# A change to a kernel

A Trainium2 kernel in raw Bass. Each change is traced through the code before it is run; then its result is given, and at the end why.

## The inputs

From the reference program:

~~~python
D_MODEL = 1024
BATCH = 1
SEQ = 256
DEPTH = 2
CTX_LEN = 256
GRID_W = 64
N_HEADS = 8
N_KV_HEADS = 2
HEAD_DIM = 64
ATTN_W = N_HEADS * HEAD_DIM
KV_W = N_KV_HEADS * HEAD_DIM
CONV_W = D_MODEL - ATTN_W
MIX_W = ATTN_W + CONV_W
IN_W = ATTN_W + 2 * KV_W + 2 * CONV_W
CONV_K = 31
D_FF = 2816
N_EXPERTS = 8
TOP_K = 2
Q_BLOCK = 128
ROPE_THETA = 10000.0
EPS = 1e-6
kernel_name = "hybrid_attn_conformer_moe_prefix_dit"
_drawn_inputs = setup_inputs
def setup_inputs(seed: int = 0) -> dict:
    key = jax.random.key(seed)
    ks = jax.random.split(key, 32)
    f32 = jnp.float32
    n_dense = (DEPTH + 1) // 2
    n_moe = DEPTH // 2
    def nrm(k, shape, scale):
        return jax.random.normal(k, shape, f32) * scale
    return dict(
        x=nrm(ks[0], (BATCH, SEQ, D_MODEL), 1.0),
        c=nrm(ks[1], (BATCH, D_MODEL), 1.0),
        ctx=nrm(ks[2], (BATCH, CTX_LEN, D_MODEL), 1.0),
        c_ctx=nrm(ks[3], (D_MODEL,), 1.0),
        w_ada=nrm(ks[4], (DEPTH, D_MODEL, 6 * D_MODEL), D_MODEL ** -0.5),
        b_ada=nrm(ks[5], (DEPTH, 6 * D_MODEL), 0.01),
        norm1_g=1.0 + nrm(ks[6], (DEPTH, D_MODEL), 0.01),
        w_in=nrm(ks[7], (DEPTH, D_MODEL, IN_W), D_MODEL ** -0.5),
        q_norm_g=1.0 + nrm(ks[8], (DEPTH, HEAD_DIM), 0.01),
        k_norm_g=1.0 + nrm(ks[9], (DEPTH, HEAD_DIM), 0.01),
        dw_w=nrm(ks[10], (DEPTH, CONV_K, CONV_W), CONV_K ** -0.5),
        dw_b=nrm(ks[11], (DEPTH, CONV_W), 0.01),
        conv_ln_g=1.0 + nrm(ks[12], (DEPTH, CONV_W), 0.01),
        conv_ln_b=nrm(ks[13], (DEPTH, CONV_W), 0.01),
        w_out=nrm(ks[14], (DEPTH, MIX_W, D_MODEL), MIX_W ** -0.5),
        norm2_g=1.0 + nrm(ks[15], (DEPTH, D_MODEL), 0.01),
        ffn_w1=nrm(ks[16], (n_dense, D_MODEL, D_FF), D_MODEL ** -0.5),
        ffn_w3=nrm(ks[17], (n_dense, D_MODEL, D_FF), D_MODEL ** -0.5),
        ffn_w2=nrm(ks[18], (n_dense, D_FF, D_MODEL), D_FF ** -0.5),
        router_w=nrm(ks[19], (n_moe, D_MODEL, N_EXPERTS), D_MODEL ** -0.5),
        router_b=nrm(ks[20], (n_moe, N_EXPERTS), 0.01),
        exp_w1=nrm(ks[21], (n_moe, N_EXPERTS, D_MODEL, D_FF), D_MODEL ** -0.5),
        exp_w3=nrm(ks[22], (n_moe, N_EXPERTS, D_MODEL, D_FF), D_MODEL ** -0.5),
        exp_w2=nrm(ks[23], (n_moe, N_EXPERTS, D_FF, D_MODEL), D_FF ** -0.5),
        final_g=1.0 + nrm(ks[24], (D_MODEL,), 0.01),
    )
def setup_inputs(seed=0):
    import zlib
    import numpy as np
    out = dict(_drawn_inputs(seed))
    spreads = {}
    factors = {'norm1_g': 8.0,
     'q_norm_g': 8.0,
     'k_norm_g': 8.0,
     'dw_b': 8.0,
     'conv_ln_g': 4.259,
     'conv_ln_b': 5.171,
     'router_b': 30.343,
     'final_g': 32.361,
     'norm2_g': 3.202}
    for name, (base, spread) in spreads.items():
        noise = np.random.default_rng([zlib.crc32(name.encode()), seed]).standard_normal(out[name].shape)
        drawn = base * np.exp(spread * noise) if base else spread * noise
        out[name] = __import__('jax').numpy.asarray(drawn.astype(out[name].dtype))
    for name, factor in factors.items():
        out[name] = (out[name] * factor).astype(out[name].dtype)
    return out
~~~

## The kernel

This version passes the check below. Parts that the changes do not touch are left out, as marked.

~~~python
from contextlib import ExitStack
import concourse.bass as bass
from concourse import mybir
ALU = mybir.AluOpType
ACT = mybir.ActivationFunctionType
F32 = mybir.dt.float32
F32R = mybir.dt.float32r
AX = mybir.AxisListType.X
P = 128
D = 1024
KT = D // P
S = 256
TT = 2 * S
HD = 64
NQ = 512
NC = 4
INW = 1792
TAPS = 31
PAD = TAPS // 2
FF = 2816
NF = FF // P
NE = 8
EPS = 1e-6
BLOCK = 32
BLOCKS = 3
C = BLOCK * BLOCKS
ROUNDS = -(-S // C)
BIG = 1000.0
SLOTS = 5
SLOT = 2 * 3 * D
OFF = [s * SLOT for s in range(SLOTS)]
TAIL = OFF[4] + SLOT
RING = TAIL + 3 * D
MOE0 = 56
STAGE = SLOTS - 1
LN_MEAN = [[7, 8, 9, 10], [1, 1, 1, 1]]
LN_SUB = [12, 2]
LN_VAR = [15, 6]
TAPS_AT_UNIT = [[7, 8], [8, 9], [9, 9], [8, 9]]
TAPS_AT_HEAD = [10, 11, 8, 11, 7, 0]
TAPS_AT_PAIR = 6
IN_TILES = 14
V_TILE = 8
MOD_TURNS = [(0, 0), (0, 1), (0, 2), (1, 1), (1, 2), (1, 0)]
MOD_PIECES = [(l, b, n) for l, b in MOD_TURNS for n in ([0, 3, 1, 2] if (l, b) == (1, 0) else range(4))]
QK_ORDER = [4, 0, 1, 2, 3]
TILE_ORDER = [list(range(IN_TILES)), [0, 1, 2, 3, 8, 4, 5, 6, 7, 9, 10, 11, 12, 13]]
LAYER = IN_TILES + KT
DIAGONALS = [(0, k) for k in range(TAPS)] + [(1, k) for k in range(TAPS - 3, TAPS)]
UNIT_DONE_AT = [[2, 4, 6, 8], [2, 4, 7, 9]]
UNIT = 2048
RING_AT = [(3, 0), (3, 1), (3, 2), (4, 0), (4, 1), (4, 2), (2, 2), (2, 0), (2, 1), (0, 0), (0, 1), (0, 2),
           (1, 0), (1, 1), (1, 2), (5, 0)]
UNITS_HELD = len(RING_AT)
CH = 3
WIDTH = [1024, 1024, 768]
NG = NE * CH
ROW_UNITS = [w // 256 for w in WIDTH]
SMALL = [1, 3, 5, 7]
LARGE = [i for i in range(NE) if i not in SMALL]
RANK_OF_POSITION = [0] + [1 + (SMALL + LARGE[1:]).index(i) for i in range(1, NE)]
BLOCKS_OF = [2 if i in SMALL else BLOCKS for i in range(NE)]
BLOCK_ORDER = [[1, 0] if i in SMALL else [0, 1, 2] for i in range(NE)]
# ... lines 64 to 70 stand in the diff
SELECTS = len(GATHERS) + 1
def unit_at(v):
    s, third = RING_AT[v % UNITS_HELD]
    return OFF[0] + s * SLOT + third * UNIT
def unit_numbers():
    h, y, n = {}, {}, 0
    for g in range(NG + 1):
        if g < NG:
            for p in range(KT // 2):
                for m in range(2):
                    h[g, p, m] = n
                    n += 1
        if g:
            for u in range(ROW_UNITS[(g - 1) % CH]):
                y[g - 1, u] = n
                n += 1
    return h, y, n
H_UNIT, Y_UNIT, UNITS = unit_numbers()
def slots(i):
    return BLOCK * BLOCKS_OF[i]
def first_row(i):
    return sum(slots(p) for p in range(i))
def before(i, r, small, large):
    each = [small if p in SMALL else large for p in range(NE)]
    return r * sum(each) + sum(each[:i])
def before_group(g, r, small, large):
    return before(g // CH, r, CH * small, CH * large) + (g % CH) * (small if g // CH in SMALL else large)
CONSTS = ["ident", "mean_d", "mean_head", "mean_conv", "rot", "halves", "before", "ones"]
SEL = 8
FIRST = SEL + 2 * P
COS = SEL + len(CONSTS) * P
SIN = COS + S
IOTA = SIN + S
REV = IOTA + ROUNDS * C
KEY = REV + NE
RANK = KEY + NE
CAP = RANK + NE
LINE = CAP + NE
NCONST = LINE + NE
def backbone(nc, t, out):
    with ExitStack() as ctx:
        def sb(name, cols, rows=P):
            return ctx.enter_context(nc.sbuf_tensor(name, [rows, cols], F32))
        def sem(name):
            return ctx.enter_context(nc.semaphore(name))
        def view(name, cols, base, at):
            return nc.alloc_sbuf_tensor_at(name, [P, cols], F32R, offset=base + 4 * at)
        ring = sb("weight_ring", RING)
        ring_base = nc.sbuf_base - 4 * RING
        slot_r = [view(f"slot_halves_{i}", SLOT, ring_base, OFF[i]) for i in range(SLOTS)]
        tail_r = view("tail_halves", RING - TAIL, ring_base, TAIL)
        xT_base = nc.sbuf_base
        xT = sb("xT", KT * TT)
        hT_base = nc.sbuf_base
        hT = sb("hT", KT * TT)
        hT_r = view("hT_halves", KT * TT, hT_base, 0)
        scr_base = nc.sbuf_base
        scr = sb("scratch", 8192)
        scr_r = view("scratch_halves", 8192, scr_base, 0)
        con_base = nc.sbuf_base
        con = sb("constants", NCONST)
        vec1 = sb("vec1", 112)
        vec2 = sb("vec2", 60)
        dwt = sb("conv_weights", 248)
        rows = scr[:, 0:4 * P]
# ... lines 136 to 153 left out
        bank = [ctx.enter_context(nc.psum_tensor(f"bank{i}", [P, 512], F32)) for i in range(8)]
# ... lines 155 to 157 left out
        def const(name):
            i = SEL + CONSTS.index(name) * P
# ... lines 160 to 178 left out
        held = nc.alloc_sbuf_tensor_at("gathered", [P, 3 * 2048], F32, offset=xT_base + 4 * 2048)
# ... lines 180 to 196 left out
        def chunk_width(g):
            return WIDTH[g % CH] // 2
        def turned(g):
            return turned_at[g == NG - 1]
# ... lines 201 to 235 left out
        tok_mm, tok_ready, lg_mm, dm_ready, ed_ready, mask_ready, pos_mm, pos_ready = (
            sem(n) for n in ["tok_mm", "tok_ready", "lg_mm", "dm_ready", "ed_ready", "mask_ready",
# ... lines 238 to 240 left out
        sel_ready, gather_mm, gathered, row_mm, row_copied = (
            sem(n) for n in ["sel_ready", "gather_mm", "gathered", "row_mm", "row_copied"])
# ... lines 243 to 272 left out
        def ada(l, b, n, s):
            F[l]["ada"][b, n] = fill([(KT, 512, 0, k_major(t["w_ada"][l], 512 * (4 * b + n), 512 * (4 * b + n + 1)))],
                                     (mod_mm, MOD_PIECES.index((l, b, n)) + 1), s)
# ... lines 276 to 347 left out
               [tail_r[:, i * TT:(i + 1) * TT] for i in range(6)]
        def piece(h, halves=False):
            n, half = divmod(h, 2)
            return slot(F[0]["w13"][n // 2], KT, 256, half * KT * 256, halves)[:, :, (n % 2) * P:(n % 2 + 1) * P]
        def f2_row(n, halves=False):
            return slot(F[0]["w2"][n // 2], 2, D, 0, halves)[:, n % 2, :]
        def piece_count(h):
            return h + 1 if h < 4 else KT + h + 1
        def h_count(k):
            return 5 + k
        def second_count(n, a):
            return KT + 2 * NF + 2 * n + 1 + a
        def mixer_tile(g, halves=False):
            l, i = divmod(g, LAYER)
            if i >= IN_TILES:
                j = i - IN_TILES
                return slot(F[l]["wo"][j // 4], KT, 512, 0, halves)[:, :, j % 4 * P:(j % 4 + 1) * P]
            w = TILE_ORDER[l][i]
            if w < V_TILE:
                c, half = divmod(w, 2)
                u = slot(F[l]["u"][c // 2], 2 * KT, 256, 0, halves)
                return u[:, half * KT:(half + 1) * KT, c % 2 * P:(c % 2 + 1) * P]
            at = 640 if w == V_TILE else 128 * QK_ORDER[w - V_TILE - 1]
            return slot(F[l]["qkv"], KT, 768, 0, halves)[:, :, at:at + P]
        def mixer_hi(g):
            l, i = divmod(g, LAYER)
            if l == 0:
                if i < IN_TILES:
                    s_, at = [(0, 4096), (0, 5120), (2, 5120)][i % 3]
                else:
                    s_, at = [(0, 4096), (0, 5120), (2, 4096), (2, 5120)][(i - IN_TILES) % 4]
            elif i < IN_TILES:
                if i == 4:
                    s_, at = 1, 2048
                else:
                    s_, at = [(2, 4096), (2, 5120), (3, 4096), (3, 5120)][(i if i < 4 else i - 1) % 4]
            else:
                j = i - IN_TILES
                s_, at = [(2, 0), (2, 1024), (2, 2048), (2, 3072), (1, 4096), (1, 5120), (0, 4096), (0, 5120)][j]
            return slot_r[s_][:, at:at + KT * P].rearrange("p (k n) -> p k n", k=KT)
        def pairs(l):
            u = [(c, qt, 0, 0) for c in range(NC) for qt in range(2)]
            if l == 0:
                u += [(c, qt, 2, 1) for c in range(NC) for qt in range(2)]
            return u
        def query_column(pair):
            c, qt, _, sg = pair
            return 8 * c + 2 * (2 * sg + qt)
        def tap_order(l):
            if l == 0:
                order = [0] * 15 + [0, 1] * 15 + [1, 2] * 15 + [2, 3] * 15 + [3] * 15
            else:
                order = [1] * 20 + [1, 2] * 7 + [2] * 3 + [2, 3] * 20 + [3] * 10
            done, steps = [0] * NC, []
            before = {}
            for n, c in enumerate(order):
                steps.append((c, done[c] + 1, before.get(c)))
                before[c] = n + 1
                done[c] += 1
            assert done == ([0, TAPS - 4, TAPS - 1, TAPS - 1] if l else [TAPS - 1] * NC)
            return steps
        TAP_STEPS = [4 * (TAPS - 1), 3 * (TAPS - 1) - 3]
        DIAG_AT_TILE = 5
        DIAG_AT_HEAD = [4, 4, 3, 2, 1, 0, 0]
        segs = [[0, 1], [0]]
# ... lines 413 to 424 stand in the diff
            return r * sum(each) + sum(each[:i])
        pv = posm[:, 0:2 * NE].rearrange("p (e n) -> p e n", n=2)
        cv = comb[:, 0:2 * NE].rearrange("p (e n) -> p e n", n=2)
        placed, gate_last = (att[:, a:a + n].rearrange("p (e n) -> p e n", n=2) for a, n in ((16, 2 * NE), (32, 2)))
        of_position = scr[:, 7424:7488].rearrange("p (i e) -> p i e", e=NE)
        parts = scr[:, 7488:7616]
        key, rank, held_by, at_position, over, slots_by, line_by = (att[:, 40 + i * NE:48 + i * NE] for i in range(7))
        def rounds(eng, body, end):
            assert ROUNDS == 3
            body(0)
            eng.wait_ge(most_ready, 1)
            n = eng.value_load(most[0:1, 0:1], min_val=0, max_val=S)
            with eng.If(n > C):
                end(0, False)
                body(1)
                end(1, False)
                body(2)
                end(2, True)
            with eng.Else():
                end(0, True)
        block = ctx.enter_context(nc.Block())
        @block.sync
        def _(sp):
            sp.dma_start(xtok[:, 0:2, :], t["x"][0].rearrange("(n p) d -> p n d", p=P)).then_inc(x_in, 16)
            sp.dma_start(xtok[:, 2:4, :], t["ctx"][0].rearrange("(n p) d -> p n d", p=P)).then_inc(ctx_in, 16)
            for n, (parts, free) in enumerate(fills):
                if n >= SLOTS:
                    sp.wait_ge(*freed[n])
                for dst, src in parts:
                    sp.dma_start(dst, src).then_inc(filled[slot_of[n]], 16)
                if n == F[0]["qkv"]:
                    sp.dma_start(con[:, FIRST:], t["constants"][:, FIRST:]).then_inc(rest_in, 16)
                if n == F[0]["wo"][1]:
                    sp.dma_start(rw[:, :].rearrange("p (k e) -> p k e", k=KT),
                                 t["router_w"][0].rearrange("(k p) e -> p k e", p=P)).then_inc(vec_in, 16)
                    sp.dma_start(rb[:, :], t["router_b"][0:1, :].to_broadcast([P, NE])).then_inc(vec_in, 16)
            def load(v, dst, src):
                if v >= UNITS_HELD:
                    sp.wait_ge(unit_done, v - UNITS_HELD + 1)
                elif v < 7:
                    sp.wait_ge(mx_mm, 2 * IN_TILES)
                else:
                    sp.wait_ge(L[1]["wo_mm"], 4 if v < 11 else KT)
                sp.dma_start(dst, src).then_inc(unit_in[v % UNITS_HELD], 16)
            def expert_weights(r):
                expert = {}
                def of_expert(name, e):
                    return t[name][0, e] if e == 0 else t[name][0, bass.ds(expert[e], 1)].rearrange("a k n -> (a k) n")
                def first(g):
                    e, j = divmod(g, CH)
                    w = WIDTH[j]
                    if e and j == 0:
                        sp.wait_ge(most_ready, 1)
                        expert[e] = sp.value_load(expert_at[0:1, e:e + 1], min_val=0, max_val=NE - 1)
                    for p in range(KT // 2):
                        for m, name in enumerate(["exp_w3", "exp_w1"]):
                            v = UNITS * r + H_UNIT[g, p, m]
                            load(v, unit(v, w), of_expert(name, e).rearrange("(k p) n -> p k n", p=P)[
                                :, 2 * p:2 * p + 2, j * 1024:j * 1024 + w])
                def second(g):
                    e, j = divmod(g, CH)
                    for u in range(ROW_UNITS[j]):
                        v = UNITS * r + Y_UNIT[g, u]
                        f0 = j * 1024 + u * 256
                        load(v, unit(v, D), of_expert("exp_w2", e)[f0:f0 + 256, :].rearrange("(q p) n -> p q n", p=P))
                for g in range(NG):
# ... lines 491 to 493 left out
                second(NG - 1)
# ... lines 495 to 504 left out
        def _(pe):
# ... lines 506 to 545 left out
            def modulate(l, b, n):
                turn = MOD_TURNS.index((l, b))
                if n == 0:
                    pe.wait_ge(mod_row, turn + 3)
# ... lines 550 to 556 left out
            def turn_modulation(l, b):
                turn = MOD_TURNS.index((l, b))
                pe.wait_ge(mod_row, turn + 4)
                pe.wait_ge(mod_done, turn)
                for n in range(4):
                    i = pe.transpose(bank[7][:, n * P:(n + 1) * P], mrow[turn % 2][:, n * P:(n + 1) * P], ident)
# ... lines 563 to 918 left out
            def landed_unit(v):
                pe.wait_ge(unit_in[v % UNITS_HELD], unit_base[v % UNITS_HELD] + 16 * (v // UNITS_HELD + 1))
            def gather(r, turn, i_, ps):
                pe.wait_ge(sel_ready, SELECTS * r + turn + 1)
                cols = C * len(GATHERS[turn])
                for c in range(FILL_ROWS[turn]):
                    k = FILL_ROWS[turn] * i_ + c
                    if r + turn == 0:
                        pe.wait_ge(tok_ready, 2 if k < KT // 2 else 4)
                    for n in range(2):
                        i = mm(ps[:, c * cols:(c + 1) * cols], h2_rows[:, n, k * P:(k + 1) * P], sel_at[turn][n],
                               start=(n == 0), stop=(n == 1))
                i.then_inc(gather_mm, 1)
            def residual_rows(pr):
                half, n = divmod(pr, 2)
                for c in range(4):
                    i = pe.transpose(bank[ROW_BANK[pr + 1]][:, c * P:(c + 1) * P], xv[:, 4 * half + c, n * P:(n + 1) * P], ident)
                i.then_inc(row_mm, 1)
            def gate_rows():
                for half in range(2):
                    for c in range(4):
                        i = mm(bank[ROW_BANK[0]][HD * half:HD * half + HD, c * P:(c + 1) * P],
                               mods[1][:, 40 + 4 * half + c, 0:1].to_broadcast([P, HD]), ident, start=True, stop=True)
                i.then_inc(row_mm, 1)
            def slots_of_tokens(r, ps):
                pe.wait_ge(sel_ready, SELECTS * (r + 1))
                for n in range(2):
                    i = pe.transpose(ps[:, n * P:(n + 1) * P], sel_last[n], ident)
                i.then_inc(gather_mm, 1)
            def scatter(n):
                for half in range(2):
                    part = slice(HD * half, HD * half + HD)
                    mm(bank[SCATTER_BANK[2 * n + half]][:, :], to_token[part, n, :], rows_01[part, :],
                       start=True, stop=True).then_inc(scatter_mm, 1)
            def second_unit(r, g, u):
                e, j = divmod(g, CH)
                cw = chunk_width(g)
                at01, at2 = turned(g)
                v = UNITS * r + Y_UNIT[g, u]
                w2 = unit(v, D)
                if u == 0:
                    pe.wait_ge(a_t01, NG * r + g + 1)
                    if e not in SMALL:
                        pe.wait_ge(a_t2, before_group(g, r, 0, 1) + 1)
                    if j == 0 and NE * r + e:
                        pe.wait_ge(yt_ready, before(e, r, 1, 2))
                landed_unit(v)
                first, last = j == 0 and u == 0, j == CH - 1 and u == ROW_UNITS[j] - 1
                def at(tile):
                    return divmod(tile, cw // P)
                for i_ in range(2):
                    a, q = at(2 * u + i_)
                    for half in range(2):
                        for b in range(2):
                            c0 = q * P + b * HD + a * BLOCK
                            quarter = slice((2 * half + b) * BLOCK, (2 * half + b + 1) * BLOCK)
                            i = mm(bank[6][quarter, :], at01[:, c0:c0 + BLOCK], w2[:, i_, half * 512:(half + 1) * 512],
                                   start=(first and i_ == 0), stop=(last and i_ == 1))
                    if i_ == 0 and e not in SMALL:
                        for half in range(2):
                            for i2 in range(2):
                                a2, q2 = at(2 * u + i2)
                                c0 = q2 * HD + a2 * BLOCK
                                quarter = slice((2 * half + i2) * BLOCK, (2 * half + i2 + 1) * BLOCK)
# ... lines 983 to 989 stand in the diff
                    pe.wait_ge(a_tok, before_group(g, r, 2, 3) + 2)
                    for q in range(nq):
                        i = pe.transpose(s01[:, q * P:(q + 1) * P], act_01[:, q * P:(q + 1) * P], ident)
                    i.then_inc(a_mm, 1)
                    if g // CH not in SMALL:
                        pe.wait_ge(a_tok, before_group(g, r, 2, 3) + 3)
                        for q in range(nq):
                            i = pe.transpose(s2[:, q * HD:(q + 1) * HD], act_2[:, q * P:(q + 1) * P], ident[0:HD, 0:HD])
                        i.then_inc(a_mm, 1)
                def pair(g, p):
                    e = g // CH
                    cw = chunk_width(g)
                    v3, v1 = UNITS * r + H_UNIT[g, p, 0], UNITS * r + H_UNIT[g, p, 1]
                    w3, w1 = unit(v3, 2 * cw), unit(v1, 2 * cw)
                    landed_unit(v3)
                    landed_unit(v1)
                    for kk in range(2):
                        k = 2 * p + kk
                        for b in BLOCK_ORDER[e]:
                            ps = sums(g, b)
                            last = b == BLOCK_ORDER[e][-1]
                            for job in range(4):
                                w = w1 if (job < 2) == (b == 1) else w3
                                a = job % 2
                                i = mm(ps[BLOCK * job:BLOCK * (job + 1), 0:cw], gathered_block(e, k, b),
                                       w[:, kk, a * cw:(a + 1) * cw], start=(k == 0), stop=(k == KT - 1))
                                if kk == 1 and last and a == 1:
# ... lines 1017 to 1030 stand in the diff
                    if g == 1 and r == 0:
                        pe.wait_ge(pos_ready, 2)
                    if g == ROW_STEP + 1 and r == 0:
                        pe.wait_ge(row_copied, 5)
                    if g == NG - 1:
                        pe.wait_ge(gathered, FILLS * (r + 1))
# ... lines 1037 to 1043 stand in the diff
                            if p == 0:
                                pe.wait_ge(L[1]["x1"], KT)
                                gate_rows()
                            else:
                                pe.wait_ge(row_copied, p)
                            residual_rows(p)
                        for turn_, k in fills_at(g, p):
                            if p == 1 and (g - 1) // CH not in SMALL:
                                pe.wait_ge(a_t2, before_group(g - 1, r, 0, 1) + 1)
                            if p >= 2:
                                pe.wait_ge(gathered, fill_of(turn_, k - 1, r))
                            gather(r, turn_, k, fill_sums(g, p))
                        if g == NG - 2 and p == 2:
                            slots_of_tokens(r, sums(g - 1, 2))
                    if g:
                        for u in range(ROW_UNITS[(g - 1) % CH]):
# ... lines 1060 to 1066 stand in the diff
                for n in range(2):
                    scatter(n)
            rounds(pe, experts, last_scatter)
        @block.gpsimd
        def _(pool):
            def rows_fetched(r):
                pool.wait_ge(row_index, r + 1)
                pool.wait_ge(row_kept, kept_before(NE - 1, r))
                for i in range(4):
                    pool.indirect_dma_start(chosen[i], None, rows_kept[:, :],
                                            bass.IndirectOffsetOnAxis(ap=row_at[:, i:i + 1], axis=0)
                                            ).then_inc(row_back, 16)
            rounds(pool, rows_fetched, lambda r, last: None)
        @block.scalar
        def _(act):
            act.dma_start(con[:, 0:FIRST], t["constants"][:, 0:FIRST]).then_inc(const_in, 16)
            act.dma_start(crows[0:8, :], t["c"].rearrange("b (a p) -> (b a) p", p=P)).then_inc(c_in, 16)
            act.dma_start(crows[8:16, :], t["c_ctx"].rearrange("(a p) -> a p", p=P)).then_inc(c_in, 16)
            act.dma_start(rows[0:48, 0:P], t["b_ada"][0].rearrange("(a p) -> a p", p=P)).then_inc(rows_in, 16)
            act.dma_start(rows[48:96, 0:P], t["b_ada"][1].rearrange("(a p) -> a p", p=P)).then_inc(rows_in, 16)
            at = 0
            for name, n in [("norm1_g", 16), ("norm2_g", 16), ("dw_b", 8), ("conv_ln_g", 8), ("conv_ln_b", 8)]:
                act.dma_start(rows[at:at + n, P:2 * P],
                              t[name].rearrange("l (a p) -> (l a) p", p=P)).then_inc(rows_in, 16)
                at += n
            for i, name in enumerate(["q_norm_g", "k_norm_g"]):
                for h in range(2):
                    act.dma_start(rows[at + 2 * i:at + 2 * i + 2, P + h * HD:P + (h + 1) * HD],
                                  t[name]).then_inc(rows_in, 16)
            for l in range(2):
                act.dma_start(rows[0:TAPS * NC, (2 + l) * P:(3 + l) * P],
                              t["dw_w"][l].rearrange("k (a p) -> (k a) p", p=P)).then_inc(rows_in, 16)
            f = act.activation
            def root_table(i):
                f(spare[0:1, i:i + 1], eps[0:1, 0:1], ACT.Sqrt)
            def norm_root(number, T, done, ps=bank[4]):
                act.wait_ge(norm_mm, number)
                f(rstd[0:T // 4, 0:P], ps[0:T // 4, 0:P], ACT.Sqrt, bias=eps[0:T // 4, 0:1]).then_inc(done, 1)
            def root(dst, bank_, T, stat, n, done):
                act.wait_ge(stat, n)
                f(dst[:, 0:T], bank_[:, 0:T], ACT.Sqrt, bias=eps[:, 0:1]).then_inc(done, 1)
            act.wait_ge(eps_ready, 1)
            act.wait_ge(vec_ready, 1)
            for v in range(2):
                f(silu_cv[:, :, v], vec1[:, 96 + 8 * v:104 + 8 * v], ACT.Silu).then_inc(silu_ready, 1)
            root_table(0)
            for c in range(0, KT, 2):
                act.wait_ge(xt_mm, c + 1)
                f(xv[:, c, :], bank[c][:, :], ACT.Copy).then_inc(xt_even, 1)
            def first_rows(n):
                act.wait_ge(mod_mm, n + 1)
                f(mrow0[n], bank[[2, 3, 6, 0][n]][:, :], ACT.Copy).then_inc(mod_row, 1)
            def modulation_rows(l, b):
                turn = MOD_TURNS.index((l, b))
                act.wait_ge(mod_mm, 4 * turn + 4)
                if turn >= 3:
                    act.wait_ge(mod_t, turn - 1)
                f(mrow[turn % 2], bank[6][:, :], ACT.Copy).then_inc(mod_row, 1)
            def mixer_halves(l, i):
                if l == 0 and i < IN_TILES:
                    if i >= 3:
                        act.wait_ge(mx_mm, i - 2)
                elif l == 0:
                    act.wait_ge(mx_mm, IN_TILES)
                    act.wait_ge(mod_t, 5)
# ... lines 1132 to 1384 left out
                        act.wait_ge(f_mm, 2 * n + 1)
                        f(aT[n], bank[n % 2][:, :], ACT.Silu).then_inc(f_silu, 1)
                        if 0 < n < NF - 1:
                            piece_halves(2 * n + 2)
                            piece_halves(2 * n + 3)
                    for n in range(2, NF):
                        second_halves(n)
                        if n in (19, 20):
                            mixer_halves(1, 2 * n - 38)
                            mixer_halves(1, 2 * n - 37)
                        if n == 21:
                            mixer_halves(1, 4)
            act.wait_ge(lg_mm, 1)
            f(lgT[1], bank[4][32:32 + NE, 0:P], ACT.Copy).then_inc(lg_ready, 1)
            for b in range(4):
                act.wait_ge(tok_mm, b + 1)
                f(h2_rows[:, b % 2, (b // 2) * 512:(b // 2 + 1) * 512], bank[b][:, :], ACT.Copy).then_inc(tok_ready, 1)
            act.wait_ge(dm_ready, 1)
            f(rt[:, 122:124], rt[:, 120:122], ACT.Exp).then_inc(ed_ready, 1)
            def rows_kept_of(e, r):
                if r:
                    act.wait_ge(row_back, 64 * r)
                for z, (rows_, b, n) in enumerate([(rows_01, 0, HD), (rows_2, 2, BLOCK)][:BLOCKS_OF[e] - 1]):
                    act.wait_ge(yt_ready, before(e, r, 1, 2) + z + 1)
                    for half in range(2):
                        at = first_row(e) + b * BLOCK
                        act.dma_start(rows_kept[at:at + n, half * 512:(half + 1) * 512],
                                      rows_[HD * half:HD * half + n, :]).then_inc(row_kept, 16)
            def experts(r):
                def gathered_rows(turn, i_, ps):
                    act.wait_ge(gather_mm, fill_of(turn, i_ + 1, r))
                    m, ks = len(GATHERS[turn]), FILL_ROWS[turn]
                    at = PLACE[GATHERS[turn][0]] * KT * C
                    to = held[:, at:at + m * KT * C].rearrange("p (b k t) -> p k b t", b=m, k=KT)
                    f(to[:, ks * i_:ks * i_ + ks, :, :], ps[:, 0:ks * m * C].rearrange("p (k b t) -> p k b t", k=ks, b=m),
                      ACT.Copy).then_inc(gathered, 1)
                def gated(g):
                    cw = chunk_width(g)
                    e = g // CH
                    act.wait_ge(a_mm, before_group(g, r, 1, 2))
                    for n, b in enumerate(BLOCK_ORDER[e]):
                        if n < BLOCKS_OF[e] - 1:
                            act.wait_ge(h_done, before_group(g, r, 1, 2) + n + 1)
                        else:
                            act.wait_ge(unit_done, UNITS * r + H_UNIT[g, KT // 2 - 1, 1] + 1)
                        part = slice(0, HD) if b == 1 else slice(HD, P)
                        f(act_rows(b)[:, 0:cw], sums(g, b)[part, 0:cw], ACT.Silu).then_inc(a_silu, 1)
                def first_turned(g):
                    cw = chunk_width(g)
                    act.wait_ge(a_mm, before_group(g, r, 1, 2) + 1)
                    f(turned(g)[0][:, 0:cw], sums(g, 0)[:, 0:cw], ACT.Copy).then_inc(a_t01, 1)
                def rows_shifted(e):
                    act.wait_ge(unit_done, UNITS * r + Y_UNIT[CH * e + CH - 1, ROW_UNITS[CH - 1] - 1] + 1)
                    if (NE - 1) * r + e:
                        act.wait_ge(row_kept, kept_before(e, r))
                    for half in range(2):
                        f(rows_2[HD * half:HD * half + BLOCK, :],
                          bank[7][HD * half + BLOCK:HD * half + HD, :], ACT.Copy).then_inc(y_shift, 1)
                if r:
                    act.wait_ge(row_added, 4 * r)
                    act.wait_ge(scatter_mm, 4 * r)
                for i_ in range(4):
                    gathered_rows(0, i_, bank[FIRST_FILL_BANK[i_]])
                for g in range(NG):
# ... lines 1449 to 1456 stand in the diff
                        for turn_, k in fills_at(g, p):
                            gathered_rows(turn_, k, fill_sums(g, p))
                    if g == NG - 2:
# ... lines 1460 to 1465 stand in the diff
                    act.wait_ge(gather_mm, FILLS * (r + 1))
                    act.dma_start(final_b, t["final_g"].rearrange("(a d) -> a d", a=1).to_broadcast([P, D])
                                  ).then_inc(final_in, 16)
                    root_table(4 + r)
                    act.wait_ge(row_added, 4 * (r + 1))
                    for i_ in range(4):
                        n, half = divmod(i_, 2)
                        act.wait_ge(scatter_added, 4 * r + i_ + 1)
                        f(hT[:, i_ * 512:(i_ + 1) * 512], ftok[:, n, half, :], ACT.Square,
                          accum_out=att[:, 2 * n + half:2 * n + half + 1]).then_inc(sqf, 1)
                    for n in range(2):
                        act.wait_ge(sumf, n + 1)
                        f(att[:, 6 + n:7 + n], att[:, 4 + n:5 + n], ACT.Sqrt, bias=eps[:, 0:1],
                          scale=1 / D).then_inc(rootf, 1)
            rounds(act, experts, last_rows)
        @block.vector
        def _(dve):
            chain = [0]
            def link(ins):
                chain[0] += 1
                ins.then_inc(dve_chain, 1)
                dve.wait_ge(dve_chain, chain[0])
            ts, tt, stt = dve.tensor_scalar, dve.tensor_tensor, dve.scalar_tensor_tensor
            link(dve.memset(silu_c[:, :], 0.0))
            dve.memset(eps[:, :], EPS).then_inc(eps_ready, 1)
            dve.wait_ge(vec_mm, 1)
            dve.tensor_copy(vec1[:, 96:112], bank[7][:, 0:16]).then_inc(vec_ready, 1)
            for c in range(1, KT, 2):
                dve.wait_ge(xt_mm, c + 1)
                dve.tensor_copy(xv[:, c, :], bank[c][:, :]).then_inc(xt_odd, 1)
            dve.memset(ypad[:, :, :, 0:PAD], 0.0)
            link(dve.memset(ypad[:, :, :, PAD + S:], 0.0))
            def norm_invert(number, T):
                dve.reciprocal(rstd[0:T // 4, 0:P], rstd[0:T // 4, 0:P]).then_inc(norm_inv, 1)
                dve.wait_ge(norm_spread, number)
            def scale(c, T, done):
                tt(hv[:, c, 0:T], xv[:, c, 0:T], bank[5][:, 0:T], ALU.mult).then_inc(done, 1)
            def residual(ps, l, c, gate, sg, done):
                x = xv[:, c, sg * S:(sg + 1) * S]
                stt(out=x, in0=ps[:, sg * S:(sg + 1) * S], scalar=mods[l][:, gate + c, sg:sg + 1],
                    in1=x, op0=ALU.mult, op1=ALU.add).then_inc(done, 1)
            def mixer_rest(l, i):
                g = LAYER * l + i
                dve.wait_ge(mx_hi, g + 1)
                tt(mixer_tile(g, True), mixer_tile(g), mixer_hi(g).bitcast(F32), ALU.subtract).then_inc(mx_lo, 1)
            def x_rest(l, k):
                dve.wait_ge(hx_hi, 2 * KT * l + k + 1)
                T = S if l and k >= KT else TT
                hi = (x_hi if k < KT else mix_hi)[l][k % KT]
                tt(x_lo[k % KT][:, 0:T], hv[:, k % KT, 0:T], hi.bitcast(F32), ALU.subtract).then_inc(hx_lo, 1)
            def piece_rest(h):
                dve.wait_ge(hi_ready, piece_count(h))
                tt(piece(h, True), piece(h), piece_head(h).bitcast(F32), ALU.subtract).then_inc(lo_ready, 1)
            def second_rest(n):
                dve.wait_ge(hi_ready, second_count(n, 0))
                tt(f2_row(n, True), f2_row(n), f2_hi[n % 2].bitcast(F32), ALU.subtract).then_inc(lo_ready, 1)
                dve.wait_ge(hi_ready, second_count(n, 1))
                tt(a_lo[n], aT[n], a_hi[n % 2].bitcast(F32), ALU.subtract).then_inc(lo_ready, 1)
            def modulation(l, b):
                turn = MOD_TURNS.index((l, b))
                dve.wait_ge(mod_t, turn + 1)
                lo = 16 * b
                bias = vec1[:, l * 48 + lo:l * 48 + lo + 16].rearrange("p (m v) -> p m v", v=1).to_broadcast([P, 16, 2])
                ps = bank[7][:, :].rearrange("p (m q) -> p m q", q=32)[:, :, 0:2]
# ... lines 1530 to 1538 left out
                dve.wait_ge(mod_done, turn + 1)
# ... lines 1540 to 1855 left out
            def rows_scaled(e, r):
                dve.wait_ge(unit_done, UNITS * r + Y_UNIT[CH * e + CH - 1, ROW_UNITS[CH - 1] - 1] + 1)
# ... lines 1858 to 1914 left out
            def experts(r):
# ... lines 1916 to 1918 left out
                def select(turn):
                    if turn < 2 and r:
                        dve.wait_ge(gather_mm, fill_of(3, KT, r - 1))
                    elif turn == 2:
                        dve.wait_ge(gather_mm, fill_of(1, 4, r))
                        if r == 0:
                            dve.wait_ge(row_mm, 5)
                    elif turn == 3:
                        dve.wait_ge(gather_mm, fill_of(2, 4, r))
                    for n in range(2):
                        to = sel_at[turn][n]
                        for i_, e in enumerate(GATHERS[turn]):
                            at = (placed if turn else pv)[:, e, n:n + 1]
# ... lines 1932 to 1941 left out
                def gated(g):
                    cw = chunk_width(g)
                    for n, b in enumerate(BLOCK_ORDER[g // CH]):
# ... lines 1945 to 1952 left out
                def rows_copied():
                    dve.wait_ge(row_mm, 1)
                    dve.tensor_copy(gate_b, bank[ROW_BANK[0]][:, :]).then_inc(row_copied, 1)
                    for pr in range(4):
                        half, n = divmod(pr, 2)
                        dve.wait_ge(row_mm, pr + 2)
                        dve.tensor_copy(ftok[:, n, half, :], bank[ROW_BANK[pr + 1]][:, :]).then_inc(row_copied, 1)
# ... lines 1960 to 1967 left out
                for g in range(NG):
                    e, j = divmod(g, CH)
                    if e and j == 1:
                        rows_scaled(e - 1, r)
                    if g and (g - 1) // CH not in SMALL:
# ... lines 1973 to 1983 left out
                    elif g == NG - 1:
# ... lines 1985 to 2013 left out
            rounds(dve, experts, last_rows)
# ... lines 2015 to 2059 left out
~~~

## The check

Each version is built for the chip and then run in the instruction-level simulator with its race detector on. The run must end, and the outputs must be finite and agree with the reference within bounds. A version can fail by a data race, a semaphore race, a deadlock, NaN or inf, wrong values, a read of memory that it has not written, or a refusal by the build. The simulator fills memory that was never written with NaN and refuses most reads of bytes that still belong to an earlier tile. The race detector takes semaphore waits and drains, with what follows from them, as order. Queue order serves between TensorE's matmuls and transposes, except in the row-tile case below; on another engine it does not order a compute instruction's write after an earlier compute instruction's read, whatever the distance. It also counts as data races, when nothing orders them, two engines on one PSUM bank and 32-partition quadrant, reads included; two matmuls from different row tiles of one tiling mode into one bank and quadrant; and two Pool instructions in which different Q7 cores both read or both write the same 16 partitions, the cores being counted from each operand's start partition. A wait on an engine's compute instruction covers its earlier compute instructions. Most reads of SBUF or PSUM bytes last written under another tensor's name are refused, padding included.

## Change 1, to the kernel above

~~~diff
--- before.py
+++ after.py
@@ -64,7 +64,7 @@
 PLACE = [3, 4, 5, 6, 1, 2, 3, 0]
 GATHERS = [(0,), (1,), (2, 3), (7, 4, 5, 6)]
 FILL_ROWS = [2, 2, 2, 1]
-FILL_STEPS = [None, [(1, 0), (1, 1), (2, 0), (2, 1)], [(4, 0), (4, 1), (5, 0), (5, 1)],
+FILL_STEPS = [None, None, [(4, 0), (4, 1), (5, 0), (5, 1)],
               [(g, p) for g in (10, 11) for p in range(4)]]
 FIRST_FILL = [0, 4, 8, 12]
 FILLS = 21
@@ -413,12 +413,13 @@
         def fill_of(turn, i, r):
             return FILLS * r + FIRST_FILL[turn] + i
         def fills_at(g, spot):
-            return [(turn, FILL_STEPS[turn].index((g, spot))) for turn in (1, 2, 3) if (g, spot) in FILL_STEPS[turn]]
+            return [(turn, FILL_STEPS[turn].index((g, spot))) for turn in (2, 3) if (g, spot) in FILL_STEPS[turn]]
         def fill_sums(g, spot):
             return sums(g - 1, 2 - spot % 2)
         FIRST_FILL_BANK = [7, 6, 5, 3]
         ROW_STEP = CH
-        ROW_BANK = [5, 2, 5, 2, 5]
+        ROW_BANK = [2, 2, 2, 2, 2]
+        NEXT_FILL_BANK = 5
         SCATTER_BANK = [0, 1, 2, 5]
         def kept_before(i, r):
             each = [32 if p in SMALL else 64 for p in range(NE - 1)]
@@ -983,7 +984,7 @@
                                 mm(bank[7][quarter, :], at2[:, c0:c0 + BLOCK], w2[:, i2, half * 512:(half + 1) * 512],
                                    start=first, stop=last)
                 i.then_inc(unit_done, 1)
-            def experts(r):
+            def expert_steps(r, begin, end):
                 def turn(g):
                     s01, s2 = sums(g, 0), sums(g, 1)
                     nq = chunk_width(g) // P
@@ -1017,14 +1018,17 @@
                                     i.then_inc(unit_done, 1)
                             if k == KT - 1 and not last:
                                 i.then_inc(h_done, 1)
-                if r:
+                if r and begin == 0:
                     pe.wait_ge(yt_ready, before(0, r, 1, 2))
                     pe.wait_ge(scatter_added, 4 * r)
-                for i_ in range(4):
-                    gather(r, 0, i_, bank[FIRST_FILL_BANK[i_]])
-                for g in range(NG):
+                if begin == 0:
+                    gather(r, 0, 0, bank[FIRST_FILL_BANK[0]])
+                    gather(r, 0, 1, bank[FIRST_FILL_BANK[1]])
+                    if r == 0:
+                        pe.wait_ge(tok_ready, 4)
+                for g in range(begin, end):
                     e, j = divmod(g, CH)
-                    for turn_ in (1, 2, 3):
+                    for turn_ in (2, 3):
                         if g in [step + 1 for step, _ in FILL_STEPS[turn_]]:
                             done = [step < g for step, _ in FILL_STEPS[turn_]].count(True)
                             pe.wait_ge(gathered, fill_of(turn_, done, r))
@@ -1037,7 +1041,15 @@
                     for p in range(KT // 2):
                         if g == 0:
                             pe.wait_ge(gathered, fill_of(0, p + 1, r))
+                        if g == CH:
+                            pe.wait_ge(gathered, fill_of(1, p + 1, r))
+                            if p < 3:
+                                gather(r, 1, p + 1, bank[NEXT_FILL_BANK])
                         pair(g, p)
+                        if g == CH - 1 and p == KT // 2 - 1:
+                            gather(r, 1, 0, bank[NEXT_FILL_BANK])
+                        if g == 0 and p < 2:
+                            gather(r, 0, p + 2, bank[FIRST_FILL_BANK[p + 2]])
                         if g and p == 0:
                             turn(g - 1)
                         if g == ROW_STEP and r == 0:
@@ -1060,7 +1072,10 @@
                             if g == NG - 1 and u == 2:
                                 turn(g)
                             second_unit(r, g - 1, u)
+            def experts(r):
+                expert_steps(r, 0, NG - 1)
             def last_scatter(r, last):
+                expert_steps(r, NG - 1, NG)
                 for u in range(ROW_UNITS[CH - 1]):
                     second_unit(r, NG - 1, u)
                 pe.wait_ge(yt_ready, before(0, r + 1, 1, 2))
@@ -1449,8 +1464,13 @@
                     e, j = divmod(g, CH)
                     if e and j == 1 and e - 1 not in SMALL:
                         rows_shifted(e - 1)
+                    if g == CH:
+                        gathered_rows(1, 1, bank[NEXT_FILL_BANK])
                     if g:
                         first_turned(g - 1)
+                    if g == CH:
+                        gathered_rows(1, 2, bank[NEXT_FILL_BANK])
+                        gathered_rows(1, 3, bank[NEXT_FILL_BANK])
                     if e and j == 1:
                         rows_kept_of(e - 1, r)
                     for p in range(KT // 2):
@@ -1460,6 +1480,8 @@
                         act.wait_ge(gather_mm, FILLS * (r + 1))
                         f(held[:, 4864:5120], sums(g - 1, 2)[:, 0:2 * P], ACT.Copy).then_inc(gathered, 1)
                     gated(g)
+                    if g == CH - 1:
+                        gathered_rows(1, 0, bank[NEXT_FILL_BANK])
                 first_turned(NG - 1)
             def last_rows(r, last):
                 if last:
~~~

### Trace

1. The hunks in order.
 - FILL_STEPS[1] becomes None. Turn 1 leaves the (g, spot) schedule.
 - `fills_at` looks at turns 2 and 3 only. ROW_BANK changes from [5, 2, 5, 2, 5] to [2, 2, 2, 2, 2]. NEXT_FILL_BANK = 5 is new.
 - `experts` on TensorE becomes `expert_steps(r, begin, end)`.
 - The prologue issues turn-0 gathers 0 and 1 (banks 7, 6), then waits `tok_ready` 4. The turn list is (2, 3).
 - In the p loop, turn-0 gathers 2 and 3 (banks 5, 3) follow pair(0,0) and pair(0,1). Turn-1 gather 0 (bank 5) follows pair(2,3). Turn-1 gathers 1, 2, 3 precede pair(3,0), pair(3,1), pair(3,2).
 - `experts` covers g = 0..22, and `last_scatter` runs g = 23 first.
 - ScalarE evacuates turn 1: row 0 after gated(2), row 1 before first_turned(2), rows 2 and 3 after it.

2. Turn 0. Do the split gathers keep the order of `gather_mm`? The increments come as 0, 1, 2, 3, and ScalarE waits `fill_of(0, i_+1, r)` = 1..4 in round 0. pair(0,0) waits `gathered` 1, then gather 2 goes out. pair(0,1) waits 2, then gather 3 goes out. pair(0,2) waits 3 and pair(0,3) waits 4. Every wait is met by a gather issued before it. Block rows: with FILL_ROWS[0] = 2, fill i holds k = 2i and 2i+1, exactly what pair p reads. All four fills are evacuated before g = 1.

3. Banks under the token copies. ScalarE reads banks 0..3 for `h2_rows` and increments `tok_ready`. pair(0,0) now starts before gathers 2 and 3, which used to carry the wait for 4. The added `pe.wait_ge(tok_ready, 4)` stands before the g loop in round 0, so neither the pairs nor gather 3 in bank 3 can meet those reads.

4. Round 1 start. `if r and begin == 0` keeps the `yt_ready` and `scatter_added` waits in front of the gathers. The call with begin = 23 skips both the prologue and these waits, as it should.

5. Turn 1 numbers in round 0. FIRST_FILL[1] = 4. Gather 0 brings `gather_mm` to 5 at the end of g = 2. ScalarE evacuates it after gated(2), giving `gathered` 5. At g = 3, p = 0: wait 5, gather 1, pair(3,0). At p = 1: wait 6, gather 2. At p = 2: wait 7, gather 3. At p = 3: wait 8, no gather. Each rewrite of bank 5 therefore follows the evacuation of the fill before it, and the wait for 8 precedes any turn-2 fill. ScalarE does row 1 before first_turned(2). TensorE issues gather 1 before `turn(2)`, so there is no cycle there.

6. Is bank 5 free at the end of g = 2? The body of `sums` is left out. `turn(1)` at g = 2, p = 0 waits for `a_tok`, which follows the activation of g = 1's sums. No printed line contradicts the use of bank 5. The placement of `sel_at[1]`, which now has to live until g = 3, is left out too.

7. `select(2)` waits `gather_mm` for `fill_of(1, 4, r)` (8 in round 0) and, in round 0, `row_mm` 5. Could the later fills hold it up? `row_mm` reaches 5 at g = 3, p = 3, after gather 3 at p = 2, so the round-0 wait set is no later than before.

8. The row copies at g = 3, round 0. The TensorE lines are:
 `if p == 0: pe.wait_ge(L[1]["x1"], KT); gate_rows()`
 `else: pe.wait_ge(row_copied, p)`
 `residual_rows(p)`.
 `gate_rows` writes `bank[ROW_BANK[0]]` and `residual_rows(pr)` writes `bank[ROW_BANK[pr + 1]]`. VectorE runs `dve.wait_ge(row_mm, 1)`, copies `bank[ROW_BANK[0]]` to `gate_b`, then waits `row_mm` `pr + 2` and copies `bank[ROW_BANK[pr + 1]]`.

9. By hand with the old list, p = 0 writes gates to bank 5 and residual 0 to bank 2. At p = 1, `row_copied` 1 means the gates have left bank 5, and residual 1 goes to bank 5. At p = 2, `row_copied` 2 frees bank 2. The wait of p is one behind the newest write, and alternation made that enough.

10. With the new list, does any wait separate the gate rows from residual 0? At p = 0, `gate_rows()` writes bank 2 on all 128 partitions and increments `row_mm` to 1. `residual_rows(0)` follows directly with transposes into bank 2 and contains no wait. VectorE's copy of bank 2 into `gate_b` becomes eligible at `row_mm` 1. Nothing orders that read before the transposes, and VectorE need not wait for `row_mm` 2 before it. The two engines meet on the same bytes of bank 2, in every quadrant.

11. The next trips repeat it. At p = 1 the wait is `row_copied` 1 (gates only), yet residual 1 overwrites residual 0, whose copy is `row_copied` 2. At p = 2 and p = 3 the waits are 2 and 3, where 3 and 4 would be the counts of the rows being overwritten. Does the new `gathered` wait help? At p = 1 it is `gathered` 6, an event between TensorE and ScalarE that says nothing of VectorE's copy, and it comes after the p = 0 conflict anyway. The Trainium skill's "PSUM — Partial Sum Buffer" page says two engines on one bank and quadrant are not arbitrated and raise a collision. It asks for guarding by bank and quadrant.

12. Is the missing order supplied elsewhere? Lines 1037-1043 stand in the diff and end at `if g == ROW_STEP and r == 0:`, and the rest of that branch is printed. TensorE awaits `row_copied` 5 only at g = 4. Nothing closes the gap.

13. The split at g = 23: `last_scatter` runs inside If or Else, each path issuing that step once per round with static semaphore targets. `unit_done` and `gather_mm` counts are unchanged by it.

14. Weighing. The fills are ordered by `gathered`, and no deadlock shows in the printed lines. The bank 2 conflict is present on every schedule: the overwrite of the gate rows and their copy have no order between them. Overwritten values may follow, but the race is met first. The forecast is a data race on PSUM bank 2 at g = 3, p = 0 of round 0.

Verdict before the run: it fails with a data race (chance of passing: 3 in 100).

### Result

The version failed with a data race.

~~~text
PsumBankConflict: PSUM bank conflict (core 0): DVE READ(bank2) and the earlier PE WRITE(bank2) both use PSUM bank 2, partitions 0-31, and nothing orders them: the earlier instruction is PE instruction #4516 and engine DVE is only synchronized with PE instructions through #4512.
Prior Instruction I-9151 :  PE Matmult out=[dt.float32@bank2_set+384:[[512, 128], [1, 128]]] in=[dt.float32@constants_set+8:[[1872, 128], [1, 128]], dt.float32@xT_set+1536:[[4096, 128], [1, 128]]] start_tensor_calc=True stop_tensor_calc=True is_transpose=True tile_size=(128, 128) tile_position=(0, 0)  update:S[row_mm]++1
Current Instruction I-22766 : DVE TensorCopy wait:S[row_mm]>=1 out=[dt.float32@scratch_set+6912:[[8192, 128], [1, 512]]] in=[dt.float32@bank2_set:[[512, 128], [1, 512]]]  update:S[row_copied]++1
~~~

## Trying a fix

Steps 10 and 11 found this. `PsumBankConflict` names the read of bank 2 into `gate_b` at `row_mm` 1 and the unordered residual transpose, PE instruction #4516. Since `ROW_BANK` now repeats one bank, each residual write needs `row_copied` at `p + 1`, the gates' copy included.

~~~diff
--- before.py
+++ after.py
@@ -1057,6 +1057,5 @@
                                 pe.wait_ge(L[1]["x1"], KT)
                                 gate_rows()
-                            else:
-                                pe.wait_ge(row_copied, p)
+                            pe.wait_ge(row_copied, p + 1)
                             residual_rows(p)
                         for turn_, k in fills_at(g, p):
~~~

The waits become 1, 2, 3 and 4, each the count of the copy whose rows are overwritten, and the existing wait for 5 covers the last rows. The needed `row_mm` increment is always issued first, so the two engines alternate without a cycle in the printed lines. The call of `rows_copied` is left out, and so is the placement of `sel_at[1]`, whose longer life could hide a second fault. A pass is likely. Chance of passing: 80 in 100.

The patched version passed the check.

The pass confirms that waiting for `row_copied` at `p + 1` closes the conflict and leaves no deadlock in the simulator; the patched version was not run on a chip. The patch cures the fault and adds no order beyond what one bank needs. It keeps the whole change. The forecast's doubt about `sel_at[1]` was a guess at left-out lines, and the check met no fault there.

## Why change 1 failed

The deciding rule is the check's: two engines on one PSUM bank and quadrant need an order, reads included. The wait for `row_mm` 1 orders VectorE's copy after the gates only; the later transposes need a wait of their own in the other direction.

Before the change, alternation supplied it: consecutive writes went to different banks, so `row_copied` `p` already covered the bank about to be reused.

A chip is exposed too: it does not arbitrate, and the gate rows could be overwritten before their copy.

The trace in hindsight. Step 10 decided it, naming the very pair in the message. Step 11's counts hold on recount, and the patched version supplies them at all four values of `p`. Step 6 rested on left-out lines (`sums`, the producer of `a_tok`, the place of `sel_at[1]`). The pass of the patched version, which keeps `NEXT_FILL_BANK = 5`, settles those doubts for the check only.

To carry over. When rotating PSUM buffers are folded into one bank, recount each reuse wait: a wait for copy p that sufficed with two alternating banks is one short with a single bank, and two writes issued back to back into that bank need the first one's copy awaited between them.
